# A change to a kernel

A Trainium2 kernel in raw Bass. Each change is traced through the code before it is run; then its result is given, and at the end why.

## The inputs

From the reference program:

~~~python
D_MODEL = 1024
BATCH = 1
SEQ = 1024
DEPTH = 1
DEC_BATCH = 8
DEC_SEQ = 4
PAST_LEN = 8192
PAGE_SIZE = 128
D_CONV = D_MODEL // 2
D_POOL = D_MODEL - D_CONV
D_MIX = D_CONV + D_POOL
CONV_WIDTH = 31
CONV_CTX = CONV_WIDTH - 1
CONV_HEADS = 8
POOL_WINDOWS = (2, 4, 8, 16)
N_POOL_GROUPS = len(POOL_WINDOWS)
POOL_GROUP = D_POOL // N_POOL_GROUPS
POOL_CTX = max(POOL_WINDOWS) - 1
N_MEM = 256
X_HEADS = 4
X_HEAD_DIM = D_MODEL // X_HEADS
D_FF = 4 * D_MODEL
LN_EPS = 1e-5
DN_ALPHA = (2.0 * DEPTH) ** 0.25
DN_BETA = (8.0 * DEPTH) ** -0.25
kernel_name = "hybrid_conv_pool_xattn_decoder_step"
_drawn_inputs = setup_inputs
def setup_inputs(seed: int = 0) -> dict:
    key = jax.random.key(seed)
    ks = iter(jax.random.split(key, 40))
    nrm = lambda shape, scale: jax.random.normal(next(ks), shape, jnp.float32) * scale
    d_in = 2 * D_CONV + D_POOL
    return {
        "x_prompt": nrm((BATCH, SEQ, D_MODEL), 1.0),
        "x_sample": nrm((DEC_BATCH, DEC_SEQ, D_MODEL), 1.0),
        "mem_prompt": nrm((BATCH, N_MEM, D_MODEL), 1.0),
        "cache_mem_k": nrm((DEPTH, DEC_BATCH, N_MEM, X_HEADS, X_HEAD_DIM), 1.0),
        "cache_mem_v": nrm((DEPTH, DEC_BATCH, N_MEM, X_HEADS, X_HEAD_DIM), DN_BETA),
        "state_conv": nrm((DEPTH, DEC_BATCH, CONV_CTX, D_CONV), 0.5),
        "state_pool": nrm((DEPTH, DEC_BATCH, POOL_CTX, D_POOL), 1.0),
        "w_in": nrm((DEPTH, D_MODEL, d_in), D_MODEL ** -0.5),
        "b_in": nrm((DEPTH, d_in), 0.02),
        "conv_w": nrm((DEPTH, CONV_WIDTH, D_CONV), CONV_WIDTH ** -0.5),
        "conv_b": nrm((DEPTH, D_CONV), 0.02),
        "gn_g": 1.0 + nrm((DEPTH, D_CONV), 0.02),
        "gn_b": nrm((DEPTH, D_CONV), 0.02),
        "pool_w": nrm((DEPTH, N_POOL_GROUPS, POOL_GROUP, POOL_GROUP), POOL_GROUP ** -0.5),
        "pool_scale": 1.0 + nrm((DEPTH, D_POOL), 0.1),
        "w_out": nrm((DEPTH, D_MIX, D_MODEL), D_MIX ** -0.5 * DN_BETA),
        "ln1_g": 1.0 + nrm((DEPTH, D_MODEL), 0.02),
        "ln1_b": nrm((DEPTH, D_MODEL), 0.02),
        "xq_w": nrm((DEPTH, D_MODEL, D_MODEL), D_MODEL ** -0.5),
        "xk_w": nrm((DEPTH, D_MODEL, D_MODEL), D_MODEL ** -0.5),
        "xv_w": nrm((DEPTH, D_MODEL, D_MODEL), D_MODEL ** -0.5 * DN_BETA),
        "xo_w": nrm((DEPTH, D_MODEL, D_MODEL), D_MODEL ** -0.5 * DN_BETA),
        "ln2_g": 1.0 + nrm((DEPTH, D_MODEL), 0.02),
        "ln2_b": nrm((DEPTH, D_MODEL), 0.02),
        "w1": nrm((DEPTH, D_MODEL, D_FF), D_MODEL ** -0.5),
        "b1": nrm((DEPTH, D_FF), 0.02),
        "w2": nrm((DEPTH, D_FF, D_MODEL), D_FF ** -0.5 * DN_BETA),
        "b2": nrm((DEPTH, D_MODEL), 0.02),
        "ln3_g": 1.0 + nrm((DEPTH, D_MODEL), 0.02),
        "ln3_b": nrm((DEPTH, D_MODEL), 0.02),
    }
def setup_inputs(seed=0):
    import zlib
    import numpy as np
    out = dict(_drawn_inputs(seed))
    spreads = {}
    factors = {'b_in': 2.689,
     'conv_b': 6.293,
     'gn_g': 21.4,
     'gn_b': 22.128,
     'ln1_g': 2.729,
     'ln1_b': 2.741,
     'ln2_g': 2.706,
     'ln2_b': 2.747,
     'b1': 4.62,
     'b2': 18.826,
     'ln3_g': 7.581,
     'ln3_b': 8.015,
     'pool_scale': 3.84}
    for name, (base, spread) in spreads.items():
        noise = np.random.default_rng([zlib.crc32(name.encode()), seed]).standard_normal(out[name].shape)
        drawn = base * np.exp(spread * noise) if base else spread * noise
        out[name] = __import__('jax').numpy.asarray(drawn.astype(out[name].dtype))
    for name, factor in factors.items():
        out[name] = (out[name] * factor).astype(out[name].dtype)
    return out
~~~

## The kernel

This version passes the check below. Parts that the changes do not touch are left out, as marked.

~~~python
from contextlib import ExitStack
import concourse.bass as bass
from concourse import mybir
P = 128
D = 1024
NB = D // P
TP = 1024
SB, ST = 8, 4
TS = SB * ST
T = TP + TS
D_CONV = 512
CB = D_CONV // P
# ... lines 13 to 25 left out
CHUNKS = ((0, 384), (384, 768), (768, 1056))
# ... lines 27 to 30 left out
SLAB = NB * P
# ... lines 32 to 36 left out
S_IN, S_K, S_V, S_E1, S_E2, S_XQ, S_XO, S_FF = 0, 12, 20, 28, 32, 36, 44, 54
# ... lines 38 to 63 left out
GROUPS, UNITS = 6, 4
NU = GROUPS * UNITS
# ... lines 66 to 114 left out
def decoder_step(nc, hidden, xT, memT, slabs, pool_w, params, consts, conv_state, pool_state, dec_kv,
# ... lines 116 to 125 left out
    O_W = O_Q + NB * BLK * 4
# ... lines 127 to 134 left out
    xl = at("x_low", [P, NB, T], f32r, O_XL)
# ... lines 136 to 140 left out
    raw = at("w_raw", [P, 2, SLAB], f32, O_W)
    raw_slots = [raw[:, b, :].rearrange("p (a n) -> p a n", a=2) for b in range(2)]
    wh = at("w_high", [P, 2, SLAB], f32r, O_W + 2 * SLAB * 4)
    wl = at("w_low", [P, 2, SLAB], f32r, O_W + 4 * SLAB * 4)
# ... lines 145 to 151 left out
    raw_slots += [s[:, b, 0:SLAB].rearrange("p (a n) -> p a n", a=2) for b in range(2)]
# ... lines 153 to 159 left out
    dpt = at("dec_prob_t", [P, 4, P], f32, O_DEC + 2048)
    dout = at("dec_out", [P, D], f32, O_DEC + 4096)
    keep_high = at("w_keep_high", [P, 4, SLAB], f32r, O_KV)
# ... lines 163 to 168 stand in the diff
    relu = at("relu", [P, 2, T], f32, O_KV + NB * T * 4)
    s3 = at("ln3_scratch", [P, 4, T], f32, O_XH)
    par = at("params", [P, NPAR], f32, O_PAR)
    con = at("consts", [P, NCONST], f32, O_CON)
    out_high = at("w_out_high", [P, 2, SLAB], f32r, O_Q + CB * BLK * 4)
    out_low = at("w_out_low", [P, 2, SLAB], f32r, O_Q + CB * BLK * 4 + 2 * SLAB * 4)
    squares = at("squares", [P, NB, T], f32, O_XH)
    turn1_high = at("w_turn1_high", [P, SLAB], f32r, O_S + 3 * T * 4)
# ... lines 177 to 179 left out
    late_high = at("w_late_high", [P, 6, SLAB], f32r, O_XH + 4 * T * 4)
    late_low = at("w_late_low", [P, 6, SLAB], f32r, O_XH + 4 * T * 4 + 6 * SLAB * 4)
# ... lines 182 to 184 left out
    sums_1 = at("product_1_sums", [P, UNITS, HT], f32, O_XH + 28 * HT * 4)
    sums_6 = at("product_6_sums", [P, UNITS, HT], f32, O_Q + 28 * HT * 4)
    sums_7 = at("product_7_sums", [P, UNITS, HT], f32, O_KV + NB * T * 4)
# ... lines 188 to 204 left out
    ps = [banks[:, b, :] for b in range(8)]
    conv_sum = banks[:, 6:8, :].rearrange("p b n -> p (b n)")
    sems = {}
    def sem(name):
        if name not in sems:
            sems[name] = ctx.enter_context(nc.semaphore(name))
        return sems[name]
    full = [sem(f"bank_full{b}") for b in range(8)]
    free = [sem(f"bank_free{b}") for b in range(8)]
    split_done, used = sem("split_done"), sem("slab_used")
# ... lines 215 to 221 left out
        def wait(self, n=None):
# ... lines 223 to 237 left out
    def slab_arrived(eng, stage, n, p, c, i, last=2):
        b = 3 * p + c
        if c == last:
            eng.wait_ge(used, n + 1)
# ... lines 242 to 279 left out
    def form_order(i, G):
        by_dve = i in BY_DVE_FORMS
        order = BY_DVE_FORMS if by_dve else BY_POOL_FORMS
        return sem("form_low_dve" if by_dve else "form_low_pool"), (4 if by_dve else 0) + len(order) * G + order.index(i) + 1
# ... lines 284 to 286 left out
    def _(sp):
        def load(n, p):
            sp.dma_start(raw[:, p, :], slabs[bass.ds(n, 1)].rearrange("a p n -> p (a n)")).then_inc(sem(f"raw_in{p}"), 16)
# ... lines 290 to 300 left out
        sp.wait_ge(split_done, 1)
# ... lines 302 to 304 left out
        sp.wait_ge(split_done, 2)
# ... lines 306 to 312 left out
        def loads(lo, hi):
            with sp.Fori(lo // 2, hi // 2) as i:
                for p in range(2):
                    sp.wait_ge(split_done, 2 * i + p - 1)
                    load(2 * i + p, p)
        loads(4, S_K)
        for n in range(S_K, S_E1):
            k = (n - S_K) % 4
            if n < S_K + 2:
                sp.wait_ge(split_done, n - 1)
            elif n >= S_K + 4:
                sp.wait_ge(split_done, n - 3)
# ... lines 325 to 327 left out
        for p in range(2):
            sp.wait_ge(split_done, S_E1 - 3 + p)
# ... lines 330 to 337 left out
        def load_next(n):
            sp.wait_ge(split_done, n - 1)
# ... lines 340 to 351 left out
        def hidden_out(j):
            p = j % 2
            sp.wait_ge(sem("block_low"), j + 1)
            sp.dma_start(hidden[:, KEPT + j, :], relu_low[:, p, :].bitcast(f32)).then_inc(sem(f"hidden_out{p}"), 16)
            sp.dma_start(hidden[:, UP + j, :], block_high(j).bitcast(f32)).then_inc(sem(f"hidden_out{p}"), 16)
        def pair_out(V):
            for p, n in ((0, 3), (1, 4)):
                sp.wait_ge(sem("square"), squared(4) - 4 * VU + 4 * V + n)
                sp.dma_start(hidden[:, 2 * V + p, :], relu[:, p, :]).then_inc(sem(f"hidden_out{p}"), 16)
        def forms_in(G):
            b = G % 2
            if G == 0:
                for p in range(2):
                    sp.wait_ge(sem(f"hidden_out{p}"), pairs_out(1))
            elif G == 1:
                sp.wait_ge(used, V_ST)
                sp.wait_ge(sem("acc_set"), NB)
            else:
                sp.wait_ge(sem("st_done"), 7 * VU + (7 * UNITS * (G - 1)))
            k = 4 * G
            for i, lo, t in ((3, k, HT), (6, k + 2, HT), (5, k + 2, 0), (0, k, 0)):
                if G == 0 and i in LAST_READ:
                    sp.wait_ge(sem("st_done"), 7 * (VU - 1) + LAST_READ[i])
                sp.dma_start(forms_full[b][:, i], hidden[:, lo:lo + 2, t:t + HT]).then_inc(sem("forms_in"), 16)
        def last_hidden_in(j):
            for h, n in ((0, UP + j), (1, KEPT + j)):
                sp.dma_start(q[:, j, h, :].bitcast(f32), hidden[:, n, :]).then_inc(sem("forms_in"), 16)
        loads(S_XO + 8, S_FF + 4)
# ... lines 380 to 389 stand in the diff
            if V == VU - 1:
                forms_in(0)
            pair_out(V)
        for j in range(4, NB):
            sp.wait_ge(split_done, S_FF + j + 1)
            load(S_FB + j - 2, j % 2)
            hidden_out(j)
        for U in range(NU):
# ... lines 398 to 400 left out
            if U % UNITS == 0 and U // UNITS + 1 < GROUPS:
                forms_in(U // UNITS + 1)
            if U >= NU - UNITS:
                if U == NU - UNITS:
                    sp.wait_ge(sem("st_done"), 7 * VU + (7 * (NU - UNITS)))
                for j in range(2 * (U - NU + UNITS), min(2 * (U - NU + UNITS) + 2, NB - 1)):
                    last_hidden_in(j)
        sp.wait_ge(sem("sums_joined"), 4 * UNITS)
        sp.wait_ge(sem("forms_in"), 64 * GROUPS + 32 * (NB - 1))
        last_hidden_in(NB - 1)
        for j in range(2, NB):
            sp.wait_ge(split_done, LATE + j - 1)
# ... lines 413 to 434 left out
    def _(pool):
# ... lines 436 to 440 left out
        def split(n, p, turn, own=0, slots=(wh, wl), freed=None, at=None):
# ... lines 442 to 444 left out
            pool.wait_ge(used, n - 1 if freed is None else freed)
            pool.sem_inc(sem("slot_turned"), 1)
            pool.tensor_tensor(high[:, slot, :], raw[:, p, :], one, ALU.mult).then_inc(high_done, 1)
            pool.wait_ge(high_done, n + 1 - S_E1)
            pool.tensor_tensor(low[:, slot, :], raw[:, p, :], high[:, slot, :].bitcast(f32), ALU.subtract).then_inc(split_done, 1)
# ... lines 450 to 467 left out
        def square_sum_6(n, c):
            scr = s3 if n == 3 else s
            a, z = CHUNKS[c]
            pool.wait_ge(sem("ln_sq6"), BY_CHUNK[n] + c + 1)
# ... lines 472 to 478 stand in the diff
            for a in range(2):
                pool.wait_ge(sem("mem_w_high"), 8 * turn + 2 * k + a + 1)
                pool.sem_inc(sem("slot_turned"), 1)
                pool.tensor_tensor(halves(wl, p)[:, a], raw_slots[k][:, a], halves(wh, p)[:, a].bitcast(f32), ALU.subtract)\
                    .then_inc(split_done if a else sem("split_half"), 1)
        def gated(i):
            a = CHUNKS[2][0] if i == CB - 1 else 0
            for c in range(3):
                if c == 2 and a:
                    own.link(pool.tensor_tensor(qf[:, i, CTX:CTX + a], s[:, 3, 0:a], s[:, 2, 0:a], ALU.mult))
                pool.wait_ge(free[3 + c], FREED["IN"][3 + c] + GATE[i] // 2 + 1)
# ... lines 490 to 610 left out
        def out_split_low(n):
# ... lines 612 to 614 left out
            if n == S_E2 + 1:
                pool.wait_ge(sem("x_restored"), NB)
                pool.tensor_tensor(turn1_low, raw[:, slot, :].rearrange("p (a n) -> p a n", a=4),
                                   turn1_high[:].bitcast(f32).rearrange("p (a n) -> p a n", a=4), ALU.subtract).then_inc(split_done, 1)
            else:
                pool.tensor_tensor(out_low[:, slot, :], raw[:, slot, :], out_high[:, slot, :].bitcast(f32), ALU.subtract)\
                    .then_inc(split_done, 1)
# ... lines 622 to 655 left out
        for c, (a, z) in enumerate(CHUNKS):
            if c < 2:
                pool.wait_ge(full[3 + c], FILLED["XQ"][3 + c] + 4)
            else:
                pool.wait_ge(used, S_XQ + 8)
# ... lines 661 to 697 left out
        def ff_low(j):
            pool.wait_ge(sem("out_w_high"), N_BY_ACT + j + 1)
            pool.sem_inc(high_done, 1)
            pool.tensor_tensor(keep_low[:, 2 + j, :], raw[:, j, :], keep_high[:, 2 + j, :].bitcast(f32), ALU.subtract)\
                .then_inc(split_done, 1)
# ... lines 703 to 717 left out
        def form_low(G, i):
            f = forms_full[G % 2][:, i]
            pool.wait_ge(sem("form_sums"), 4 + (4 * (G + 1)))
            pool.wait_ge(sem("form_high"), 4 + (7 * G + FORM_HIGHS.index(i) + 1))
# ... lines 722 to 730 left out
                pool.wait_ge(sem("st_done"), 7 * VU - 2 + 2 * (j - 4))
# ... lines 732 to 738 left out
        for U in range(NU):
            G = U // UNITS
# ... lines 741 to 746 left out
        for j in range(2):
            pool.wait_ge(sem("late_w_high"), j + 1)
            pool.tensor_tensor(wl[:, j, :], raw[:, j, :], wh[:, j, :].bitcast(f32), ALU.subtract).then_inc(split_done, 1)
        for j in range(2, NB):
            pool.wait_ge(sem("late_w_high"), j + 1)
            pool.tensor_tensor(late_low[:, j - 2, :], raw[:, j % 2, :], late_high[:, j - 2, :].bitcast(f32), ALU.subtract)\
                .then_inc(split_done, 1)
# ... lines 754 to 769 left out
    def _(pe):
# ... lines 771 to 777 left out
        def slab_chunk(stage, p, c, i, parts, a, z, ready, signal, slots=(wh, wl), slot=None):
            b = 3 * p + c
            slot = p if slot is None else slot
            take(b, FREED[stage][b] + i)
            for k in range(NB):
                if ready:
                    ready(c, k)
                w = slice(k * P, (k + 1) * P)
                high, low = parts(k, a, z)
                last = product(ps[b][:, 0:z - a], slots[0][:, slot, w], slots[1][:, slot, w], high, low, k == 0, k == NB - 1)
            last.then_inc(signal, 1)
        def slab(stage, n, p, i, parts, chunks=CHUNKS, ready=None, slots=(wh, wl), slot=None):
            pe.wait_ge(split_done, n + 1)
            for c, (a, z) in enumerate(chunks):
                slab_chunk(stage, p, c, i, parts, a, z, ready, used if c == len(chunks) - 1 else full[3 * p + c], slots, slot)
        def pair_by_chunks(stage, n0, ready, i=0, parts=None, slots=(wh, wl), after=None, crossed=False):
            for c, (a, z) in enumerate(CHUNKS):
                for p in range(2):
                    if c == 0:
                        pe.wait_ge(split_done, n0 + p + 1)
                    slab_chunk(stage, p, c, i, parts or x_parts, a, z, ready if p == 0 else None,
                               used if c == 2 else full[3 * p + c], slots, 1 - p if crossed else p)
# ... lines 800 to 803 left out
        def x_parts(k, a, z):
            return xh[:, k, a:z], xl[:, k, a:z]
        def q_parts(k, a, z):
            return q[:, k, 0, a:z], q[:, k, 1, a:z]
        def pairs(stage, n0, lo, hi, parts, chunks=CHUNKS, ready=None):
# ... lines 809 to 822 stand in the diff
            for p in range(2):
                pe.wait_ge(sem("split_half"), 2 * i + p + 1)
                take(3 * p, FREED["K"][3 * p] + i)
                for k in range(NB):
                    if k == 4:
                        pe.wait_ge(split_done, S_K + 2 * i + p + 1)
                    w = slice(k * P, (k + 1) * P)
                    last = product(ps[3 * p][:, 0:NMEM], wh[:, p, w], wl[:, p, w], mem[:, 0, k], mem[:, 1, k], k == 0, k == 7)
                last.then_inc(used, 1)
# ... lines 832 to 845 left out
        for i in range(2):
            for n in range(4):
                p = n % 2
                pe.wait_ge(sem("split_half"), S_V - S_K + 4 * i + n + 1)
                for mt in range(2):
# ... lines 851 to 856 left out
                    for k in range(2):
                        if mt == 0 and k == 1:
                            pe.wait_ge(split_done, S_V + 4 * i + n + 1)
# ... lines 860 to 862 left out
                    if mt == 1:
                        last.then_inc(used, 1)
# ... lines 865 to 869 left out
        def half_chunk(stage, p, turn, k0, m, c, ready=None, slots=(wh, wl), pivoted=False, block_of=None):
# ... lines 871 to 886 left out
            last.then_inc(used if m == 1 and c == 2 else full[b], 1)
        def half_slab(stage, n, p, turn, k0, blocks=(0, 1), ready=None):
            pe.wait_ge(split_done, n + 1)
# ... lines 890 to 913 left out
        pe.wait_ge(split_done, S_E1 + 2)
# ... lines 915 to 925 left out
        pe.wait_ge(split_done, S_E1 + 3)
# ... lines 927 to 930 left out
        pe.wait_ge(split_done, S_E1 + 4)
# ... lines 932 to 967 left out
        def out_block(c, turn, m):
            a, z = CHUNKS[c]
            if c == m == 0:
                pe.wait_ge(split_done, S_E2 + turn + 1)
# ... lines 972 to 1038 left out
        def dec_scores(n):
            g, h = divmod(n, HEADS)
            if n == 0:
                pe.wait_ge(sem("dec_q"), HEADS)
                take(DSCORE, FREED["DS"][DSCORE])
            keys = dec_chunk(n)
            for f in range(2):
                for j in range(4):
                    last = pe.matmul(ps[DSCORE][32 * j:32 * j + 32, g * NMEM:(g + 1) * NMEM], qz[:, 2 * h + f, 4 * g + j, :],
                                     keys[:, j, f * NMEM:(f + 1) * NMEM], start=(h == 0 and f == 0),
                                     stop=(h == 3 and f == 1), tile_position=(0, 32 * j))
            last.then_inc(sem("dec_used"), 1)
# ... lines 1051 to 1058 left out
        def dec_values(n):
            g, half, mt = n // 4, n // 2 % 2, n % 2
# ... lines 1061 to 1083 left out
        for c, (a, z) in enumerate(CHUNKS):
            for p in range(2):
                if c == 0:
                    pe.wait_ge(split_done, S_XQ + 6 + p + 1)
                slab_chunk("XQ", p, c, 3, x_parts, a, z, None, used if c == 2 else full[3 * p + c], slot=1 - p)
                if c == 1:
                    scores(p)
        for i in range(3):
# ... lines 1092 to 1094 left out
            if i == 2:
                dec_scores(1)
            values(i, 0)
# ... lines 1098 to 1106 stand in the diff
        dec_scores(5)
        values(3, 0)
        dec_scores(6)
        values(3, 1)
        dec_scores(7)
# ... lines 1112 to 1118 left out
        def first_pass(j, c):
            if c == 0:
                pe.wait_ge(split_done, S_XO + j + 1)
            pe.wait_ge(sem("o_low"), 8 + 4 * c)
            b = 3 * (j % 2) + c
            high, low, slot = (keep_high, keep_low, j % 4) if 2 <= j < 6 else (wh, wl, j % 2)
            xo_chunk(j, c, b, FREED["XO0"][b] + j // 2, slot, high, low, used if j < 2 and c == 1 else full[b])
        def second_pass(k):
            j = SECOND[k]
            if k < 2:
                pe.wait_ge(split_done, S_XO + 8 + k + 1)
                high, low, slot = again[:, :, 0], again[:, :, 1], j
            elif 2 <= j < 6:
# ... lines 1132 to 1180 left out
        for j, c in W1_ORDER:
            p = j % 2
            if c == 0:
                pe.wait_ge(split_done, S_FF + j + 1)
# ... lines 1185 to 1210 left out
            last.then_inc(sem("st_done"), 1)
# ... lines 1212 to 1215 left out
        def unit_product(U, i):
            G, f, b = U // UNITS, 7 * U + i, U // UNITS % 2
            if U % UNITS == 0:
                pe.wait_ge(*form_order(i, G))
# ... lines 1220 to 1224 left out
            else:
                pe.wait_ge(sem("st_added"), f - 3)
# ... lines 1227 to 1233 left out
            last.then_inc(sem("st_done"), 1)
# ... lines 1235 to 1237 left out
        def hidden_ready(c, k):
            if c == 0 and k in (0, NB - 1):
                pe.wait_ge(sem("forms_in"), 64 * GROUPS + (32 * NB if k else 32 * (NB - 1)))
        def down_chunk(j, c):
# ... lines 1242 to 1244 left out
            if c == 0:
                pe.wait_ge(split_done, LATE + j + 1)
            if c == 0 and j < 2:
                pe.wait_ge(sem("st_added"), 7 * NU - 3 + b // 2)
# ... lines 1249 to 1254 left out
            last.then_inc(used if c == 2 else full[b], 1)
# ... lines 1256 to 1315 left out
        stats_last()
    @block.scalar
    def _(act):
# ... lines 1319 to 1325 stand in the diff
                first_high(1)
            act.wait_ge(sem(f"x_in{i}"), 16)
            act.copy(xh[:, f, a:z], xf[:, f, a:z]).then_inc(sem("x_high"), 1)
        act.wait_ge(sem("mem_in"), 16)
        act.copy(mem[:, 0], memf[:, 1]).then_inc(sem("mem_high"), 1)
        act.wait_ge(sem("const_in"), 32)
        def in_high(n):
            p = n % 2
            act.wait_ge(sem(f"raw_in{p}"), 16 * (n // 2 + 1))
            act.wait_ge(used, n - 1)
            act.copy(wh[:, p, :], raw[:, p, :]).then_inc(sem("in_w_high"), 1)
        def gate_part(i, n, j, func, bias):
            p = n % 2
            for c, (a, z) in enumerate(CHUNKS):
                b = slab_arrived(act, "IN", n, p, c, n // 2)
# ... lines 1341 to 1352 left out
        def pool_inputs(g):
            n = POOLED[g]
            p, turn = n % 2, n // 2
            for c, (a, z) in enumerate(CHUNKS):
# ... lines 1357 to 1365 left out
                if z > TP:
                    own.wait()
                    act.wait_ge(free[b], FREED["IN"][b] + turn + 1)
        def pool_outputs(g):
            n = POOLED[g]
            p, turn = n % 2, n // 2
            act.wait_ge(free[3 * p], FREED["IN"][3 * p] + turn + 1)
            act.wait_ge(free[3 * p + 1], FREED["IN"][3 * p + 1] + turn + 1)
# ... lines 1374 to 1380 left out
        def slab_high(n):
# ... lines 1382 to 1384 left out
            act.wait_ge(used, n - 1)
            for a in range(2):
                act.copy(halves(wh, p)[:, a], raw_slots[k][:, a]).then_inc(sem("mem_w_high"), 1)
# ... lines 1388 to 1435 left out
        for j in range(NB):
            slab_high(S_K + 2 + j)
            b = slab_arrived(act, "K", S_K + j, j % 2, 0, j // 2, last=0)
            act.copy(kf[:, j, :], ps[b][:, 0:NMEM]).then_inc(sem("tap_product_k_full"), 1)
            act.copy(kh[:, j, :], ps[b][:, 0:NMEM]).then_inc(free[b], 1)
# ... lines 1441 to 1454 left out
        def v_part(i):
            act.wait_ge(used, S_V + 4 * (i + 1))
            act.wait_ge(full[i], FILLED["V"][i] + 1)
            w = slice(i * 512, (i + 1) * 512)
            for mt in range(2):
# ... lines 1460 to 1463 left out
                else:
                    ins.then_inc(sem("v_full"), 1)
                    act.copy(vh[:, mt, w], ps[b][:]).then_inc(free[b], 1)
# ... lines 1467 to 1477 left out
        for mt in range(2):
            act.copy(vh[:, mt, 0:512], vf[:, mt, 0:512]).then_inc(sem("v_full"), 1)
        act.wait_ge(sem("v_full"), 4)
        act.dma_start(v_out, vf[:]).then_inc(sem("v_out"), 16)
        for i in range(CB):
            rows = slice(32 * i, 32 * i + 32)
            act.copy(gsel[rows], ident[rows, 32 * i:32 * i + 6].unsqueeze(2).broadcast_to([32, 6, P // 2])).then_inc(sem("gn_select"), 1)
        row = slice(0, CHUNKS[0][1])
        act.wait_ge(full[6], FILLED["GM"][6] + 1)
        act.copy(s[:, 1, row], ps[6][:, row]).then_inc(free[6], 1)
# ... lines 1488 to 1495 left out
        def gn_outputs(c):
            a, z = CHUNKS[c]
            for i in range(CB + 1):
# ... lines 1499 to 1503 left out
                if i:
                    act.wait_ge(sem("gn_out"), CB * c + i)
                    act.copy(q[:, i - 1, 0, a:z], qf[:, i - 1, T + a:T + z]).then_inc(sem("mix_high"), 1)
        def out_high_half(n):
            slot = n % 2
            act.wait_ge(sem(f"raw_in{slot}"), 16 * (n // 2 + 1 - MEM_SLABS // 4))
            if n == S_E2 + 1:
                act.wait_ge(split_done, S_E1)
                high = turn1_high[:]
            else:
                act.wait_ge(used, {S_E2 + 2: S_E2, S_E2 + 3: S_E2, S_XQ + 1: S_E2 + 1, S_XQ + 2: S_E2 + 3}[n])
                high = wh[:, 0, :] if n == S_XQ + 1 else out_high[:, slot, :]
            act.copy(high, raw[:, slot, :]).then_inc(sem("out_w_high"), 1)
# ... lines 1517 to 1521 left out
        def ln_1():
            def first(c):
# ... lines 1524 to 1527 left out
                act.copy(first_round[:, a:z], xf[:, 0, a:z]).then_inc(sem("first_round"), 1)
# ... lines 1529 to 1536 left out
            mean_square, std, affine = ln_parts(1, s)
# ... lines 1538 to 1542 left out
            for c in (1, 2):
                square(c, 0, 3)
                mean_square(c - 1)
                std(c - 1)
                square(c, 3, 5)
                if c == 1:
                    affine(0, 0)
                    square(c, 5, 7)
                    first(2)
                    square(c, 7, NB)
                    affine(0, 1)
                else:
# ... lines 1555 to 1563 stand in the diff
        def ln_parts(n, scr, x=xf):
            def mean_square(c):
                a, z = CHUNKS[c]
                act.wait_ge(full[c], FILLED[f"T{n}"][c] + 1)
                act.activation(scr[:, 0, a:z], ps[c][:, 0:z - a], ACT.Square).then_inc(sem("ln_mean_sq"), 1)
            def std(c):
                a, z = CHUNKS[c]
# ... lines 1571 to 1579 stand in the diff
                        act.activation(x[:, j, a:z], x[:, j, a:z], ACT.Identity, scale=col(f"ln{n}_g", j),
                                       bias=col(f"ln{n}_b", j)).then_inc(sem("x_norm"), 1)
                    if j > 4 * half and n < 3:
                        act.wait_ge(sem("x_norm"), NB * (3 * (n - 1) + c) + j)
                        act.copy(xh[:, j - 1, a:z], xf[:, j - 1, a:z]).then_inc(sem("x_norm_high"), 1)
            return mean_square, std, affine
        def up_chunk(j, c):
# ... lines 1587 to 1589 left out
            if c == 0 and j >= 2:
                act.wait_ge(sem(f"hidden_out{p}"), units_out(j - 2) if j not in (4, 5) else pairs_out(VU - 1))
# ... lines 1592 to 1594 left out
        def ln_chunks(n, scr):
            mean_square, std, affine = ln_parts(n, scr)
# ... lines 1597 to 1610 left out
            def ff_high(j):
                p = j % 2
                act.wait_ge(sem(f"raw_in{p}"), 16 * ((S_FF + j) // 2 + 1 - MEM_SLABS // 4))
                act.wait_ge(used, S_XO + 5 + j)
                act.copy(keep_high[:, 2 + j, :] if j < 2 else wh[:, p, :], raw[:, p, :]).then_inc(sem("out_w_high"), 1)
# ... lines 1616 to 1624 left out
            act.wait_ge(used, S_XO + 4)
# ... lines 1626 to 1703 left out
        def dec_prob_t():
            act.wait_ge(sem("dec_pt_full"), 1)
            act.copy(dpt[:].rearrange("p m n -> p (m n)"), ps[DTURNED][:]).then_inc(free[DTURNED], 1)
        def dec_out(g, half):
            act.wait_ge(sem("dec_used"), 8 + 4 * g + 2 * half + 2)
            if g:
                act.wait_ge(sem("dec_picked"), 1)
            act.copy(dout[:, half * 512:(half + 1) * 512], ps[6 + half][:]).then_inc(free[6 + half], 1)
        def pivot_kept(stage, c, b):
            a, z = CHUNKS[c]
            act.wait_ge(full[b], FILLED[stage][b] + 1)
            act.copy(s[:, 2, a:z], ps[b][:, 0:z - a]).then_inc(free[b], 1)
# ... lines 1716 to 1734 left out
        act.copy(q[:, :, 0, TP:T], ps[DPICK][:, 0:NMEM].rearrange("p (f n) -> p f n", n=TS)).then_inc(sem("o_high"), 1)
# ... lines 1736 to 1750 left out
                act.wait_ge(sem("st_done"), 7 * VU + (f - 7))
# ... lines 1752 to 1756 left out
        def up_high_out(j, squares_before):
            act.wait_ge(sem("square"), squares_before)
            act.copy(block_high(j), relu[:, j % 2, :]).then_inc(sem("unit_high"), 1)
# ... lines 1760 to 1766 left out
        def x_high(k):
            act.wait_ge(sem("form_sums"), k + 1)
            act.copy(xs_high[:, k], xs_full[:, k]).then_inc(sem("form_high"), 1)
        def up_high(f):
            V, q = divmod(f, 7)
            i = UP_ORDER[q]
            if f < 4:
                act.wait_ge(used, S_FF + 3 + f // 2)
            else:
                act.wait_ge(sem("st_done"), f - 3)
# ... lines 1777 to 1780 left out
            act.copy(wh_up[:, f % 4, :], up_source(V, i)).then_inc(sem("w_form_high"), 1)
        def up_copy(V):
            act.wait_ge(sem("st_done"), 7 * V + 1)
            if V:
                act.wait_ge(sem("up_sums"), 7 * (V - 1) + 2)
            act.copy(by_banks(up_part[:, 0, :]), pair(7 * V)).then_inc(sem("up_read"), 1)
        def up_relu(V, q, n, p, a):
            act.wait_ge(sem("up_sums"), 7 * V + n)
            if q in (1, 3):
                act.wait_ge(sem(f"hidden_out{p}"), pairs_out(V - 1))
# ... lines 1791 to 1842 left out
        for U in range(NU):
            G = U // UNITS
# ... lines 1845 to 1850 left out
        def late_w_high(j):
            n = LAST + j
            act.wait_ge(sem(f"raw_in{j % 2}"), 16 * (n // 2 + 1 - MEM_SLABS // 4))
            act.wait_ge(sem("st_done"), 7 * VU + (7 * NU if j else 7 * NU - 4))
            if j < 2:
                act.copy(wh[:, j, :], raw[:, j, :]).then_inc(sem("late_w_high"), 1)
                return
            if j >= 6:
                act.wait_ge(sem("sums_joined"), 4 * UNITS)
            act.copy(late_high[:, j - 2, :], raw[:, j % 2, :]).then_inc(sem("late_w_high"), 1)
# ... lines 1861 to 1867 left out
        mean_square, std, affine = ln_parts(3, s3, acc)
# ... lines 1869 to 1877 left out
        for c in (1, 2):
# ... lines 1879 to 1882 left out
            if c == 2:
                act.wait_ge(sem("row_added"), 20 + SUMMED[1])
                act.wait_ge(full[3], FILLED["T3"][3] + 1)
                for i in range(4):
                    rows = slice(32 * i, 32 * i + 32)
                    act.copy(s3[rows, 3, 0:P], ident[rows, 32 * i:32 * i + 1].broadcast_to([32, P])).then_inc(sem("gn_select"), 1)
            affine(c - 1, 0)
            square_3(c, 6, NB)
            if c == 1:
                affine(c - 1, 1)
# ... lines 1893 to 1896 left out
        act.copy(s3[:, 2, a:z], ps[2][:, 0:z - a]).then_inc(sem("tail_mean"), 1)
# ... lines 1898 to 1901 left out
        affine(1, 1)
        act.wait_ge(full[6], FILLED["S3"][6] + 1)
        act.copy(s3[:, 0, a:z].rearrange("p (i n) -> p i n", i=4), banks[:, 3:7, 0:w4]).then_inc(sem("tail_rstd"), 1)
# ... lines 1905 to 1910 left out
                .then_inc(sem("y_by_act"), 1)
    @block.vector
    def _(dve):
# ... lines 1914 to 1921 stand in the diff
                first_low(1)
            dve.wait_ge(sem("x_high"), i + 1)
            tt(xl[:, f, a:z], xf[:, f, a:z], xh[:, f, a:z].bitcast(f32), ALU.subtract).then_inc(sem("x_low"), 1)
# ... lines 1925 to 1967 left out
        def e1_join(j, *chunks):
            dve.wait_ge(sem("x_restored"), j + 1)
            for c in chunks:
                a, z = CHUNKS[c]
                b = 3 * (j % 2) + c
                if b == 5:
                    dve.wait_ge(used, S_E1 + j // 2 + 1)
# ... lines 1975 to 2029 left out
        def norm_parts(n, scr, x=xf):
# ... lines 2031 to 2045 left out
            def centre(c, h):
                a, z = CHUNKS[c]
                dve.wait_ge(full[c], FILLED[f"T{n}"][c] + 1)
                x4 = x[:, 4 * h:4 * h + 4, a:z]
                ins = tt(x4, x4, over_blocks(ps[c][:, 0:z - a], 4), ALU.subtract)
                if h == 0:
                    own.done(ins)
                else:
                    ins.then_inc(free[c], 1)
                    dve.wait_ge(free[c], FREED[f"T{n}"][c] + 1)
# ... lines 2056 to 2074 left out
        def ff_low(j):
            dve.wait_ge(sem("out_w_high"), N_BY_ACT + j + 1)
            dve.wait_ge(split_done, S_FF + j)
            tt(wl[:, j % 2, :], raw[:, j % 2, :], wh[:, j % 2, :].bitcast(f32), ALU.subtract).then_inc(split_done, 1)
        def ln_last(n, scr, join, late):
# ... lines 2080 to 2086 left out
            variance, centre, invert, scale = norm_parts(n, scr)
# ... lines 2088 to 2122 left out
        def ln_1():
            variance, centre, invert, scale = norm_parts(1, s)
            def join(j, c):
                a, z = CHUNKS[c]
                stage, b, turn = "E2", 3 * (j % 2) + c, j // 2
                if c == 2:
                    stage, b = E2_LAST[j]
                    turn = E2_LAST[:j].count((stage, b))
                if c == 2 and j % 2:
                    dve.wait_ge(used, S_E2 + j // 2 + 1)
                else:
                    dve.wait_ge(full[b], FILLED[stage][b] + turn + 1)
                tt(xf[:, j, a:z], xf[:, j, a:z], ps[b][:, 0:z - a], ALU.add).then_inc(free[b], 1)
                dve.wait_ge(free[b], FREED[stage][b] + turn + 1)
                if j:
                    dve.sem_inc(sem("row_joined"), 1)
# ... lines 2139 to 2177 left out
            join(0, 1)
# ... lines 2179 to 2181 left out
            centre(0, 0)
# ... lines 2183 to 2187 left out
            centre(0, 1)
            blocks(1, 6, 7)
            join(0, 2)
# ... lines 2191 to 2195 left out
            centre(1, 0)
            blocks(2, 5, 6)
            invert(1)
            blocks(2, 6, NB)
            scale(1, 0)
            centre(1, 1)
# ... lines 2202 to 2210 stand in the diff
        with dve.Fori(0, 3) as i:
            for p in range(2):
                for c, (a, z) in enumerate(CHUNKS):
# ... lines 2214 to 2308 left out
        def xo_join(j, c):
            a, z = CHUNKS[c]
            b = 3 * (j % 2) + c
            if j < 2 and c == 1:
                dve.wait_ge(used, S_XO + j + 1)
# ... lines 2314 to 2332 left out
        def join_late(k):
            a, z = CHUNKS[2]
            j, b = SECOND[k], LATE_BANKS[k % 4]
            dve.wait_ge(used, S_XO + 3 + k)
# ... lines 2337 to 2373 left out
        def form_sums(G, *which):
            f = forms_full[G % 2]
            terms = {2: (3, 6, ALU.add), 3: (0, 3, ALU.subtract), 1: (2, 0, ALU.subtract), 4: (5, 1, ALU.subtract)}
            for i in which:
                x, y, op = terms[i]
                if i == 2:
                    dve.wait_ge(sem("forms_in"), 64 * (G + 1))
                else:
                    dve.wait_ge(sem("form_sums"), 4 + (4 * G + {3: 1, 1: 2, 4: 3}[i]))
                tt(f[:, i], f[:, x], f[:, y], op).then_inc(sem("form_sums"), 1)
        def form_low(G, i):
            dve.wait_ge(sem("form_sums"), 4 + (4 * (G + 1)))
            dve.wait_ge(sem("form_high"), 4 + (7 * G + FORM_HIGHS.index(i) + 1))
            tt(forms_low[G % 2][:, i], forms_full[G % 2][:, i], forms_high[G % 2][:, i].bitcast(f32), ALU.subtract)\
                .then_inc(sem("form_low_dve"), 1)
        def unit_weight_sums(U, *which):
            b11, b12, b21, b22 = (raw[:, U % 2, k * 256:(k + 1) * 256] for k in range(4))
# ... lines 2391 to 2401 left out
        def add_product(U, i):
            u = U % UNITS
            target = (sums_1[:, u, :], sums_6[:, u, :], acc[:, 4 + u, HT:T], sums_7[:, u, :], acc[:, 4 + u, 0:HT],
                      acc[:, u, 0:HT], acc[:, u, HT:T])[i]
            dve.wait_ge(sem("st_done"), 7 * VU + (7 * U + i + 1))
            out, y = by_banks(target), pair(7 * U + i)
# ... lines 2408 to 2414 stand in the diff
                tt(out, out, y, ALU.add).then_inc(sem("st_added"), 1)
# ... lines 2416 to 2429 stand in the diff
            dve.wait_ge(sem("sums_joined"), 4 * UNITS)
            own.link(tt(acc[:, 4 + u, 0:HT], acc[:, 4 + u, 0:HT], acc[:, 4 + u, HT:T], ALU.add))
        def join_last(u):
            for b in (4 + u, u):
                own.done(tt(acc[:, b, HT:T], acc[:, b, HT:T], sums_7[:, u, :], ALU.add))
        def block_low(j):
            dve.wait_ge(sem("unit_high"), j + 1)
            tt(relu_low[:, j % 2, :], relu[:, j % 2, :], block_high(j).bitcast(f32), ALU.subtract).then_inc(sem("block_low"), 1)
        def x_low(k, formed):
# ... lines 2439 to 2441 left out
        def up_weight_sums(V):
            b11, b12, b21, b22 = raw[:, 0, 0:512], raw[:, 0, 512:1024], raw[:, 1, 0:512], raw[:, 1, 512:1024]
# ... lines 2444 to 2448 left out
            else:
                dve.wait_ge(used, S_FF + 2)
# ... lines 2451 to 2455 left out
        def up_sum(V, n, out, x, y, product, needed=0):
            if product:
                dve.wait_ge(sem("st_done"), 7 * V + product)
# ... lines 2459 to 2461 left out
        def up_unit(V):
            d, e, g = (by_banks(up_part[:, k, :]) for k in range(3))
            m2, m6, m5, m4, m7, m3 = (pair(7 * V + q) for q in range(1, 7))
            dve.wait_ge(sem("up_read"), 5 * V + 1)
# ... lines 2466 to 2471 stand in the diff
            up_sum(V, 5, m5, m5, e, 0, 4)
            up_sum(V, 6, m4, m4, e, 0, 4)
            if V + 1 < VU:
# ... lines 2475 to 2478 left out
        def sum_set(j):
            dve.wait_ge(sem("sum_begun"), j + 1)
            ins = stt(acc[:, j, :], xl[:, j, :].bitcast(f32), ALPHA, acc[:, j, :], ALU.mult, ALU.add)
            if j >= UNITS:
# ... lines 2483 to 2487 left out
        dve.wait_ge(used, S_FF)
# ... lines 2489 to 2493 left out
        block_low(0)
# ... lines 2495 to 2497 left out
        block_low(1)
# ... lines 2499 to 2502 left out
        x_low(1, 2)
        x_low(0, 2)
# ... lines 2505 to 2511 stand in the diff
        for j in range(4, NB):
            if j == NB - 1:
# ... lines 2514 to 2518 left out
            block_low(j)
# ... lines 2520 to 2525 left out
        for U in range(NU):
            G, r = divmod(U, UNITS)
            for i in range(7):
                add_product(U, i)
                if U + 2 < NU and i in (3, 4, 5):
                    unit_weight_sums(U + 2, *((0, 1), (2,), (3,))[i - 3])
                if G + 1 < GROUPS:
                    turn = {(1, 1): 2, (1, 6): 3, (2, 1): 1, (2, 2): 4}.get((r, i))
                    if turn is not None:
                        form_sums(G + 1, turn)
                    turn = {(2, 6): 2, (3, 1): 1, (3, 6): 3}.get((r, i))
                    if turn is not None:
# ... lines 2538 to 2543 stand in the diff
            pivot, total = ps[6 + c % 2][:, 0:z - a], ps[7 - c % 2][:, 0:z - a]
            if c == 0 and j >= UNITS:
                join_first(j - UNITS)
# ... lines 2547 to 2565 left out
        def blocks_3(c, lo, hi):
            for j in range(lo, hi):
                block_3(c, j)
                if c == 0 and j >= UNITS:
                    join_last(j - UNITS)
# ... lines 2571 to 2678 left out
~~~

## The check

Each version is built for the chip and then run in the instruction-level simulator with its race detector on. The run must end, and the outputs must be finite and agree with the reference within bounds. A version can fail by a data race, a semaphore race, a deadlock, NaN or inf, wrong values, a read of memory that it has not written, or a refusal by the build. The simulator fills memory that was never written with NaN and refuses most reads of bytes that still belong to an earlier tile.

## Change 1, to the kernel above

~~~diff
--- before.py
+++ after.py
@@ -163,6 +163,7 @@
     keep_low = at("w_keep_low", [P, 4, SLAB], f32r, O_KV + 16384)
     again = at("w_again", [P, 2, 2, SLAB], f32r, O_XH)
     gsel = at("gn_select", [P, 6, P // 2], f32, O_S + 2048)
+    blank = s[:, 3, 0:2 * P]
     parts = [s[:, k, 0:TP] for k in range(2)] + [at("tap_part", [P, TP], f32, O_KV + 2 * T * 4)[:]]
     sums = at("window_sums", [P, 2, T], f32, O_KV)
     acc = at("ffn_sum", [P, NB, T], f32, O_KV)
@@ -380,10 +381,12 @@
         hidden_out(0)
         load_next(S_UP)
         load_next(S_UP + 1)
-        for j in range(1, 4):
+        for j in range(1, 3):
             hidden_out(j)
         for V in range(VU):
             for p in range(2):
+                if (V, p) == (0, 1):
+                    hidden_out(3)
                 sp.wait_ge(sem("w_form_low"), 7 * V + 6 + p)
                 sp.wait_ge(sem("weight_sums"), 4 * (V + 1))
                 load(S_UP + 2 * V + 2 + p, p)
@@ -472,7 +475,7 @@
             pool.tensor_tensor(scr[:, 1, a:z], scr[:, 1, a:z], scr[:, 3, a:z], ALU.add).then_inc(sem("ln_sq6_used"), 1)
         def low(n):
             p = n % 2
-            pool.wait_ge(sem("in_w_high"), n + 1)
+            pool.wait_ge(sem("in_w_high"), n + 3)
             pool.tensor_tensor(wl[:, p, :], raw[:, p, :], wh[:, p, :].bitcast(f32), ALU.subtract).then_inc(split_done, 1)
         def mem_low(k, turn):
             p = k % 2
@@ -809,14 +812,24 @@
             with pe.Fori(lo, hi) as i:
                 for p in range(2):
                     slab(stage, n0 + 2 * i + p, p, i, parts, chunks, ready)
+        pe.wait_ge(sem("x_low"), 1)
+        for _ in range(7):
+            pe.matmul(ps[7][:, 0:2 * P], blank[:, 0:P], blank, start=True, stop=True)
         def x_ready(c, k):
             for i, (f, a, _) in enumerate(PIECES):
                 if (k, CHUNKS[c][0]) == (f.start, a):
-                    pe.wait_ge(sem("x_low"), i + 1)
+                    pe.wait_ge(sem("x_low"), i + (3 if i < 4 else 4))
+        def x_and_slab_0(c, k):
+            if (c, k) == (0, NB // 2):
+                pe.wait_ge(split_done, S_IN + 1)
+            x_ready(c, k)
+        def slab_1(c, k):
+            if (c, k) == (0, NB // 2):
+                pe.wait_ge(split_done, S_IN + 2)
         for p, c in ((0, 0), (1, 0), (0, 1), (0, 2), (1, 1), (1, 2)):
             if c == 0:
-                pe.wait_ge(split_done, S_IN + p + 1)
-            slab_chunk("IN", p, c, 0, x_parts, *CHUNKS[c], x_ready if p == 0 else None, used if c == 2 else full[3 * p + c])
+                pe.wait_ge(sem("x_low"), 7 if p else 2)
+            slab_chunk("IN", p, c, 0, x_parts, *CHUNKS[c], slab_1 if p else x_and_slab_0, used if c == 2 else full[3 * p + c])
         pairs("IN", S_IN, 1, 6, x_parts)
         pe.wait_ge(sem("mem_low"), 1)
         with pe.Fori(0, 4) as i:
@@ -1098,9 +1111,11 @@
             if i == 2:
                 dec_scores(2)
             scores(2 * i + 3)
+            if i == 2:
+                dec_scores(3)
             values(i, 1)
-            if i >= 1:
-                dec_scores(0 if i == 1 else 3)
+            if i == 1:
+                dec_scores(0)
         prob_transposes(3, 0)
         dec_scores(4)
         prob_transposes(3, 1)
@@ -1319,7 +1334,8 @@
         own = Own(act, "act_own")
         def first_high(p):
             act.wait_ge(sem(f"raw_in{p}"), 16)
-            act.copy(wh[:, p, :], raw[:, p, :]).then_inc(sem("in_w_high"), 1)
+            act.copy(wh[:, p, 0:SLAB // 2], raw[:, p, 0:SLAB // 2]).then_inc(sem("in_w_high"), 1)
+            act.copy(wh[:, p, SLAB // 2:], raw[:, p, SLAB // 2:]).then_inc(sem("in_w_high"), 1)
         first_high(0)
         for i, (f, a, z) in enumerate(PIECES):
             if i == 4:
@@ -1555,9 +1571,8 @@
                     out_high_half(S_XQ + 1)
                     square(c, 5, NB)
                     affine(1, 0)
-                    affine(1, 1)
-            mean_square(2)
-            std(2)
+                    mean_square(2)
+                    affine(1, 1, lambda: std(2))
             out_high_half(S_XQ + 2)
             affine(2, 0)
             affine(2, 1)
@@ -1571,9 +1586,11 @@
                 act.wait_ge(sem("ln_var"), 3 * (n - 1) + c + 1)
                 y = ps[3 + c][:, 0:z - a]
                 act.activation(y, y, ACT.Sqrt, bias=col("eps")).then_inc(sem("ln_std"), 1)
-            def affine(c, half):
+            def affine(c, half, between=None):
                 a, z = CHUNKS[c]
                 for j in range(4 * half, 4 * half + 5):
+                    if between and j == 4 * half + 2:
+                        between()
                     if j < 4 * half + 4:
                         if j % 2 == 0:
                             act.wait_ge(sem("ln_scaled"), 4 * c + 12 * (n - 1) + j // 2 + 1)
@@ -1914,8 +1931,12 @@
         own = Own(dve, "dve_own")
         stt, tt, ts = dve.scalar_tensor_tensor, dve.tensor_tensor, dve.tensor_scalar
         def first_low(p):
-            dve.wait_ge(sem("in_w_high"), p + 1)
-            tt(wl[:, p, :], raw[:, p, :], wh[:, p, :].bitcast(f32), ALU.subtract).then_inc(split_done, 1)
+            h = SLAB // 2
+            dve.wait_ge(sem("in_w_high"), 2 * p + 1)
+            tt(wl[:, p, 0:h], raw[:, p, 0:h], wh[:, p, 0:h].bitcast(f32), ALU.subtract).then_inc(sem("x_low"), 1)
+            dve.wait_ge(sem("in_w_high"), 2 * p + 2)
+            tt(wl[:, p, h:], raw[:, p, h:], wh[:, p, h:].bitcast(f32), ALU.subtract).then_inc(split_done, 1)
+        dve.memset(blank, 0.0).then_inc(sem("x_low"), 1)
         first_low(0)
         for i, (f, a, z) in enumerate(PIECES):
             if i == 4:
@@ -2202,9 +2223,9 @@
             scale(1, 1)
             variance(2)
             centre(2, 0)
+            centre(2, 1)
             invert(2)
             scale(2, 0)
-            centre(2, 1)
             scale(2, 1)
             x_lows_last(1)
         ln_1()
@@ -2408,7 +2429,7 @@
             if i == 1 and U in (0, 2):
                 dve.wait_ge(sem(f"hidden_out{U // 2}"), units_out(NB - 1))
             if i == 3 and U >= NU - UNITS:
-                dve.wait_ge(sem("sums_joined"), 4 * u + 4)
+                dve.wait_ge(sem("sums_joined"), 4 * u + (4 if u == UNITS - 1 else 3))
             if i in (0, 1, 3) and U < UNITS:
                 dve.tensor_copy(out, y).then_inc(sem("st_added"), 1)
             else:
@@ -2416,14 +2437,15 @@
         def join(u, i):
             first, sixth, seventh = sums_1[:, u, :], sums_6[:, u, :], sums_7[:, u, :]
             c11, c12 = acc[:, u, 0:HT], acc[:, 4 + u, 0:HT]
-            dve.wait_ge(sem("st_added"), 7 * (NU - UNITS + u) + min(i + 1, 2))
+            dve.wait_ge(sem("st_added"), 7 * (NU - UNITS + u) + (5 if i == 6 and u < UNITS - 1 else min(i + 1, 2)))
             if i == 0:
                 tt(c11, c11, first, ALU.add).then_inc(sem("sums_joined"), 1)
             elif i == 1:
                 tt(sixth, sixth, first, ALU.add).then_inc(sem("sums_joined"), 1)
-            else:
+            elif i == 2:
                 dve.wait_ge(sem("sums_joined"), 4 * u + 2)
                 tt(seventh, seventh, sixth, ALU.add).then_inc(sem("sums_joined"), 1)
+            else:
                 tt(c12, c12, sixth, ALU.add).then_inc(sem("sums_joined"), 1)
         def join_first(u):
             dve.wait_ge(sem("st_added"), 7 * (NU - UNITS + u + 1))
@@ -2466,6 +2488,7 @@
             up_sum(V, 1, m2, m2, d, 2)
             up_sum(V, 2, e, m6, d, 3)
             if V == 0:
+                block_low(3)
                 x_low(3, 4)
             up_sum(V, 3, g, m5, e, 4, 2)
             up_sum(V, 4, e, m7, e, 6, 3)
@@ -2505,7 +2528,6 @@
         block_low(2)
         tt(s4, s4, h12, ALU.add).then_inc(sem("form_sums"), 1)
         x_low(2, 3)
-        block_low(3)
         for V in range(VU):
             up_unit(V)
         dve.wait_ge(sem("w_form_low"), 7 * VU)
@@ -2538,6 +2560,8 @@
                         form_low(G + 1, turn)
                 elif i < 3:
                     join(r, i)
+                if G + 1 == GROUPS and i == (2 if r == UNITS - 1 else 6):
+                    join(r, 6)
         variance, centre, invert, scale = norm_parts(3, s3, acc)
         def block_3(c, j):
             a, z = CHUNKS[c]
~~~

### Trace

1. Inventory, in diff order.
- `blank`: view of row 3 of `s`, 256 fp32 columns.
- SP: `hidden_out(3)` moves to `(V, p) == (0, 1)`.
- Pool `low`: waits for `in_w_high` at n+3.
- PE: seven matmuls of `blank` into `ps[7]`, new `x_low` numbers, slabs 0 and 1 gated by half.
- PE: `dec_scores(3)` moves before `values(2, 1)`.
- ACT: `first_high` in halves; `mean_square(2)` and `std(2)` placed around and inside `affine(1, 1)`.
- DVE: `memset` and a split `first_low`; `centre(2, 1)` before `invert(2)`.
- DVE: `join` gains a deferred i=6 part; the `sums_joined` wait becomes 3 for u<3.
- DVE: `block_low(3)` moves into `up_unit(0)`.

2. `blank`: who writes it before PE reads it? `dve.memset(blank, 0.0)` raises `x_low` to 1, and PE waits for 1. The operands are fp32 in SBUF, 128 stationary and 256 moving columns. The output is 1 KiB of one bank, within the Trainium skill's PSUM rule of one bank per matmul. All seven have `start=True` and nothing accumulates over them. Printed IN chunks use banks 0 to 5. Later PE writes to bank 7 follow on the same queue, and the TensorE page states that matmuls complete in program order.

3. Could another writer touch row 3 of `s` while PE reads it? The gate code (`s[:, 3, 0:a]`) works on IN products, signalled by `full` or `used` from later PE matmuls, hence after the blank reads. The added raw slots take `s[:, b, 0:SLAB]` for b 0 and 1 only; `gsel` lies at byte 2048. The first writer of row 3 is on left-out lines; no printed line puts one before the IN products.

4. `x_low` by hand on DVE: memset 1; first half of slab 0, 2; pieces 0 to 3, 3 to 6; first half of slab 1, 7; piece 4, 8. `x_ready` asks i+3 for i<4: piece 0 at 3, piece 3 at 6. For i=4 it asks 8. PE asks 2 before slab 0 and 7 before slab 1. All agree. Every printed increment is on DVE.

5. Do halves cover the columns read? k=0..3 reads columns 0 to 511, and SLAB//2 is 512. At (0, 4), `x_and_slab_0` waits for `split_done` 1 and `slab_1` for 2, which the second halves raise. Chunks 1 and 2 follow on the same queue. The wait on x_low 7 comes after slab 0's chunk 0; DVE reaches 7 without needing any PE result, so there is no cycle.

6. `in_w_high`: slab 0 gives 1 and 2, slab 1 gives 3 and 4, slab n≥2 gives n+3. `first_low(p)` waits for 2p+1 and 2p+2: 1, 2, 3, 4. `low(2)` waits for 5, `low(11)` for 14. SP reloads `raw` after `split_done` 1: the DVE second-half subtraction raises it, DVE being strict FIFO, and both ACT copies had finished by its waits. The WAR is closed.

7. SP and `block_low(3)`: can this cycle? At (0, 0) SP needs `w_form_low` 6 and `weight_sums` 4. `up_high(4)` and `up_high(5)` need `st_done` 1 and 2. DVE in `up_unit(0)` passes `up_sum` 1 and 2 on products 2 and 3, then runs `block_low(3)`, which needs `unit_high` 4 from ACT's earlier work. Nothing there needs SP's load.

8. Could ACT stall on `hidden_out1` before `up_high(5)`? `up_relu` waits for `hidden_out{p}` at q 1 and 3. The first output, m2+d, is ready at sum 1; with p=0 it needs only `hidden_out(2)`, already issued ahead of the V loop. Outputs apart from it need sum 4 (product 6) or product 7, by when six forms exist. The exact call order is left out, but the data order permits no circle.

9. Does the later `block_low(3)` race on `relu[:, 1]`? The next write to it is `up_relu` at V=0, behind `pairs_out(-1)` on `hidden_out1`. If that count covers both earlier units, as its role implies, it includes `hidden_out(3)`'s DMAs, which wait for `block_low` 4. `relu_low[:, 1]` is protected by `up_chunk(3, 0)` waiting for `units_out(1)` before its relu, which precedes `unit_high` 4. DMA order on `hidden_out1` is unchanged: unit 1, unit 3, then the pairs. The body of `pairs_out` is left out.

10. `dec_scores(3)`: g=0, h=3, no `take`, bank `DSCORE`, same order 0, 1, 2, 3 on `dec_used`. It was adjacent to `values(2, 1)` and swaps with it. `dec_scores(2)` already runs amid such products. The chunk load is left out; printed code ties it to nothing in `values`.

11. LN: `mean_square(2)` waits for `full[2]`, whose DVE joins (`blocks(2, 6, NB)`) precede `scale(1, 0)`; the squares of chunk 2 were issued before it (`square(c, 5, NB)`). `affine(1, 1)` does j=4, 5, then `std(2)` waits for `ln_var` 3. DVE gives this in `variance(2)` after `scale(1, 1)`, independently of the remaining affines. The `x_norm` numbers are unaffected because `std` increments `ln_std`. No cycle.

12. `centre(2, 1)` before `invert(2)`: it reads `ps[2]` and changes blocks 4 to 7 of x. `invert` works on the deviation in bank 5. `centre(2, 1)` raises and waits for `free[2]`, so it is complete before both scales. Other callers of `affine` get `between=None`.

13. `join`, u=0 (U=20): sums_joined 1, 2, 3 at i=0, 1, 2. `add_product(20, 3)` waits for 3, so `sums_7` is complete. Product i=4 is added to c12, giving `st_added` 145. After i=6, `join(0, 6)` waits for 140+5=145 and adds `sixth` to c12; count 4. The sixth sum was awaited through 4u+2 in join 2. u=1 waits for 7, u=2 for 11.

14. Last, u=3: at i=2, join 2 gives 15 and `join(3, 6)` 16, waiting for `st_added` 161+2. `add_product(23, 3)` waits for 16, so adding product 4 to c12 is ordered. Is `sixth` overwritten early? `sums_6` starts at 28·528·4 bytes, which is 14 rows of T, hence q block 7; `last_hidden_in(7)` waits for 16. `late_w_high` for j≥6 also waits for 16. DVE order makes 16 cover every deferred join. `join_first` waits for 16 too.

15. Forecast: no fault was found. The riskiest new access is the deferred `c12 += sixth`, closed by the `st_added` +5 wait and by the consumers' `sums_joined` 16. Residual doubt lies in left-out users of `x_low` and of row 3 of `s`, and in `pairs_out`. The version is expected to pass.

Verdict before the run: it passes the check (chance of passing: 85 in 100).

### Result

The version passed the check.

## Why change 1 passed

A near version failed with a data race:

~~~text
RaceCondition: Single-core race (core 0)
READ(ffn_sum_80) without proper synchronization with prior op WRITE(ffn_sum_80) which is DVE instruction #981, but this READ is only synchronized with DVE instructions through #979.
Prior Instruction I-15812 : DVE TensorTensor wait:S[st_done]>=243 out=[dt.float32@ffn_sum_80_set+6336:[[8448, 128], [1, 528]]] in=[dt.float32@ffn_sum_80_set+6336:[[8448, 128], [1, 528]], dt.float32@bank_set+2048:[[4096, 128], [512, 2], [1, 264]]] op=AluOpType.add  update:S[st_added]++1
[cut]
~~~

From that version to this one:

~~~diff
--- before.py
+++ after.py
@@ -2430,5 +2430,5 @@
                 dve.wait_ge(sem(f"hidden_out{U // 2}"), units_out(NB - 1))
             if i == 3 and U >= NU - UNITS:
-                dve.wait_ge(sem("sums_joined"), 4 * u + 3)
+                dve.wait_ge(sem("sums_joined"), 4 * u + (4 if u == UNITS - 1 else 3))
             if i in (0, 1, 3) and U < UNITS:
                 dve.tensor_copy(out, y).then_inc(sem("st_added"), 1)
@@ -2438,5 +2438,5 @@
             first, sixth, seventh = sums_1[:, u, :], sums_6[:, u, :], sums_7[:, u, :]
             c11, c12 = acc[:, u, 0:HT], acc[:, 4 + u, 0:HT]
-            dve.wait_ge(sem("st_added"), 7 * (NU - UNITS + u) + min(i + 1, 2))
+            dve.wait_ge(sem("st_added"), 7 * (NU - UNITS + u) + (5 if i == 6 and u < UNITS - 1 else min(i + 1, 2)))
             if i == 0:
                 tt(c11, c11, first, ALU.add).then_inc(sem("sums_joined"), 1)
~~~

The version holds because the delayed addition `tt(c12, c12, sixth, ALU.add)` waits for the product addition it follows. With the wait `(5 if i == 6 and u < UNITS - 1 else min(i + 1, 2))`, `join(0, 6)` needs `st_added` 145, `join(1, 6)` 152 and `join(2, 6)` 159. Those are the counts raised by product 4.

The near version asked for only 2 past the base. Its message names a write at +6336 = 6 · 1056 elements, which is `acc[:, 6, 0:HT]`, with input from banks 4 and 5 (+2048, two runs 512 apart). That is `add_product(22, 4)`: 243 = 84 + 159, where 84 fits `7 * VU` with VU 12. The reader is likely `join(2, 6)`, which then waited for 156. It was ordered only through #979, likely `join(2, 2)`, awaited as `sums_joined` 11 by product 3. Why u = 2 rather than 0 or 1 is likely the waits in `unit_weight_sums`, which stops after U = 21; its body is left out.

The other differing line covers the opposite order. For u = 3 the join runs at i = 2, before product 4, so product 3 waits for `sums_joined` 16 rather than 15. Lowering that line alone is not run.

The rule comes from the message and the code: DVE issue order does not order a read after a write. The VectorE page says the same.

The trace in hindsight. The forecast was right. Step 13 decided it, with 140 + 5 = 145 and waits of 3, 7 and 11; step 14 adds 15, 16 and 161 + 2 for the last unit. These recount correctly. Step 8 rests on the left-out call order of `up_relu` (its "p=0" is assumed), step 9 on the left-out body of `pairs_out`, step 3 on unseen writers of row 3 of `s`, and step 10 on the left-out chunk load. The pass settles those doubts for the checker: no deadlock and no race was reported there. It settles nothing about the chip.

To carry over. When a DVE update of a shared accumulator moves past another DVE update of the same bytes, recount its wait for the new predecessor, and recount the following update's wait for every unit where the order stays the old one.
